# A change to a kernel

A Trainium2 kernel in raw Bass. Each change is traced through the code before it is run; then its result is given, and at the end why.

## The inputs

From the reference program:

~~~python
D_MODEL = 1024
BATCH = 1
SEQ = 512
DEPTH = 1
CHUNK = 64
QBLK = 128
A_QBLK = CHUNK
HEAD_DIM = 64
A_HEADS = 8
A_DIM = A_HEADS * HEAD_DIM
IDX_HEADS = 8
IDX_DIM = 64
TOPK_MAX = 256
B_HEADS = 8
B_DIM = B_HEADS * HEAD_DIM
C_HEADS = 4
C_HEAD_DIM = 128
C_DIM = C_HEADS * C_HEAD_DIM
N_MEM = 256
N_BRANCH = 3
D_FF = ((8 * D_MODEL // 3 + 255) // 256) * 256
REL_BUCKETS = 32
REL_MAX_DIST = 128
EPS = 1e-6
SPLIT_SIZES = (A_DIM, A_DIM, A_DIM, IDX_HEADS * IDX_DIM, IDX_DIM, IDX_HEADS,
               B_DIM, B_DIM, B_DIM, C_DIM, N_BRANCH * D_MODEL)
N_IN = sum(SPLIT_SIZES)
DEPTH_2 = 2
N_A = DEPTH_2 // 2
N_B = DEPTH_2 - N_A
PLE_DIM = 256
ROPE_THETA = 10000.0
A_HEADS_2 = 4
A_DQK = 128
A_DV = 256
A_QK = A_HEADS_2 * A_DQK
A_VW = A_HEADS_2 * A_DV
A_CONV = 4
A_CHUNK = 64
A_COLS = 2 * A_QK + 3 * A_VW + 2 * A_HEADS_2
B_KV_HEADS = 4
B_HD = 128
DILATED_GROUPS = ((128, 1), (512, 4), (2048, 16))
B_GROUPS = len(DILATED_GROUPS)
B_QW = B_GROUPS * B_KV_HEADS * B_HD
def setup_inputs(seed=0):
    out = dict(first_inputs(seed))
    for name, value in second_inputs(seed + 1).items():
        if name != "x":
            out[name + "_2"] = value
    return out
def setup_inputs(seed=0):
    import zlib
    import numpy as np
    out = dict(_drawn_inputs(seed))
    spreads = {}
    factors = {'b_gate': 8.0,
     'g_mem': 8.0,
     'g_mix_post': 3.319,
     'g_ffn_pre': 3.147,
     'g_ffn_post': 4.719,
     'hnorm_a_2': 3.598,
     'norm_kv_2': 8.0,
     'knorm_2': 8.0,
     'norm_b_2': 8.0,
     'qnorm_b_2': 8.0,
     'ple_norm_2': 7.307}
    for name, (base, spread) in spreads.items():
        noise = np.random.default_rng([zlib.crc32(name.encode()), seed]).standard_normal(out[name].shape)
        drawn = base * np.exp(spread * noise) if base else spread * noise
        out[name] = __import__('jax').numpy.asarray(drawn.astype(out[name].dtype))
    for name, factor in factors.items():
        out[name] = (out[name] * factor).astype(out[name].dtype)
    return out
~~~

## The kernel

This version passes the check below. Parts that the changes do not touch are left out, as marked.

~~~python
from contextlib import ExitStack
import math
import numpy as np
import concourse.bass as bass
from concourse import mybir
F32 = mybir.dt.float32
F32R = mybir.dt.float32r
ALU = mybir.AluOpType
ACT = mybir.ActivationFunctionType
AX_X = mybir.AxisListType.X
ds = bass.ds
P = 128
S = 512
NT = S // P
D = 1024
KD = D // P
SLAB = 2048
HALF = 512
N_MEM = 256
# ... lines 20 to 23 left out
BUCKETS = 32
SPAN = 640
# ... lines 26 to 37 left out
BASE, EV_A, EV_V, COUNT = {}, {}, {}, dict(STAGES)
# ... lines 39 to 41 left out
        BASE[name], EV_A[name], EV_V[name] = g, a, v
# ... lines 43 to 55 left out
SCALED = {"mem": 0, "x": 2, "ffn": 6, "a2": 10, "g0": 14, "kv3": 18, "g1": 22}
PIECES = {"post": 2, "fpost": 2, "g0": 4, "kv3": 4, "g1": 4}
WHOLE_ORDER = {"wout": 0, "ffn_out": 1, "pp0": 2, "pp1": 3}
V_GAIN = {n: 8 * i for i, n in enumerate(["x", "mem", "ffn", "a2", "kv3", "b3", "g0", "g1"])}
V_BGATE, V_CONV, V_HEAD, V_ROWS = 64, 88, 120, 128
# ... lines 61 to 63 left out
PACK = 1280
ROW_AT = [0, 128, 384, 768]
def constants():
    p, f = np.arange(P)[:, None], np.arange(P)[None, :]
    sq = np.zeros((P, len(SQ), P), np.float32)
# ... lines 69 to 72 left out
    sq[:, SQ["mmask"]] = np.where(p <= f, 0.0, NEG)
    sq[:, SQ["adm"]] = np.where((p < 64) & (f >= 64), FILL, 0.0)
    rel = (np.arange(SPAN) - 511).astype(np.int32)
    n = np.abs(rel)
# ... lines 77 to 83 stand in the diff
    q, k = p, np.arange(4 * P)[None, :] - 3 * P
    dil = np.zeros((P, 256 + 512 + 512), np.float32)
    dist = q - k
    dil[:, 0:256] = np.where((dist >= 0) & (dist <= 128), 0.0, NEG)[:, 256:]
    for i, r in ((0, 4), (1, 16)):
        dil[:, 256 + 512 * i:768 + 512 * i] = np.where((dist >= 0) & (dist % r == 0), 0.0, NEG)
    pick = np.zeros((4, 4, P), np.float32)
    for h in range(4):
        pick[h, h] = 1.0
    return {"c_sq": sq.reshape(P, -1), "c_onehot": onehot, "c_rope": rope, "c_dil": dil,
# ... lines 94 to 97 left out
BESIDE_A, RATE_A = [("bqk", s) for s in range(4)], 2
# ... lines 99 to 106 left out
def over_slabs(eng, stage, body, first=0, count=None, unroll=2):
# ... lines 108 to 119 left out
def _program(nc, A, ctx):
# ... lines 121 to 126 left out
    def sem(name):
        return ctx.enter_context(nc.semaphore(name))
    resid = place("resid", 0, NT * D)
    R3 = resid[:].rearrange("p (t d) -> p t d", t=NT)
    raw = place("raw", 16, 2 * SLAB)
    w_hi = place("w_hi", 32, 2 * SLAB, F32R)
    w_lo = place("w_lo", 48, 2 * SLAB, F32R)
    h_hi = place("h_hi", 64, KD * S, F32R)
    h_lo = place("h_lo", 80, KD * S, F32R)
# ... lines 136 to 167 left out
    ROW = NT * D
    junk = arena("junk", 88, D)
    xs = arena("xs", 0, ROW)
    xs_mem = arena("xs_mem", 40, 2 * D)
    mem_rows = arena("mem_rows", 32, 2 * D)
    vec_rows = arena("vec_rows", 48, P)
    memT_hi = arena("memT_hi", 72, KD * N_MEM, F32R)
    memT_lo = arena("memT_lo", 80, KD * N_MEM, F32R)
    cqT = arena("cqT", 0, 4 * S)
    yc_hi, yc_lo = arena("yc_hi", 0, 4 * S, F32R), arena("yc_lo", 8, 4 * S, F32R)
    mkT, mv = arena("mkT", 64, 4 * N_MEM), arena("mv", 68, 2 * HALF)
# ... lines 179 to 181 left out
    masks, work = arena("masks", 48, PACK), arena("work", 53, PACK)
# ... lines 183 to 191 left out
    onehot = arena("onehot", 54, SPAN, parts=BUCKETS)
    rel_sb = arena("rel_sb", 57, 8, parts=BUCKETS)
    bias_row = arena("bias_row", 60, SPAN, parts=8)
    bias = arena("bias", 66, 8 * S)
    offset = [arena(f"offset{a}", 53 + 2 * a, S) for a in range(2)]
# ... lines 197 to 219 left out
    k3, v3 = arena("k3", 16, NT * HALF), arena("v3", 24, NT * HALF)
    k3T, z3T = arena("k3T", 32, 4 * S), arena("z3T", 40, 4 * S)
    q3 = [arena(f"q3{g}", 48 + 8 * g, NT * HALF) for g in range(3)]
    q3T = arena("q3T", 0, 12 * S)
    rope_gc, rope_gs = arena("rope_gc", 72, NT * P), arena("rope_gs", 74, NT * P)
    rope_t = arena("rope_t", 76, HALF)
    rope_u = arena("rope_u", 82, HALF)
    prob3 = [arena(f"prob3{a}", 64 + 6 * a, 3 * S) for a in range(4)]
    prob3T = [place(f"prob3T{a}", 80 + 2 * a, S) for a in range(2)]
    prob_y = place("prob_y", 84, S)
# ... lines 230 to 236 stand in the diff
    slab_in = [sem("slab_in0"), sem("slab_in1")]
    hi_made, lo_made, slab_used = sem("hi_made"), sem("lo_made"), sem("slab_used")
    ev_a, ev_v = sem("emptied_by_scalar"), sem("emptied_by_vector")
    raw_init = sem("raw_init")
    t_done, t_hi, t_lo = sem("transposed"), sem("transposed_hi"), sem("transposed_lo")
    n_sq, n_ms, n_rs, n_xs = sem("norm_sumsq"), sem("norm_meansq"), sem("norm_rstd"), sem("norm_scaled")
    r_tile, r_cols, tile_done = sem("resid_tile_updated"), sem("resid_cols_updated"), sem("whole_tile_done")
    chain_v, chain_a = sem("vector_chain"), sem("scalar_chain")
    col_made, bias_mm, bias_row_made = sem("col_made"), sem("bias_mm"), sem("bias_row_made")
    x_mm, x_relu, x_acc = sem("index_mm"), sem("index_relu"), sem("index_acc")
    at_log, at_neg, at_exp, at_norm = sem("logits"), sem("logits_negated"), sem("exponents"), sem("probs")
    at_tr, at_trc, at_out, at_hi, at_lo = (sem(n) for n in ("probs_T", "probs_T_copied", "attn_out", "attn_hi", "attn_lo"))
    selected = sem("selected")
    sums_made, st_sl = sem("sums_constants"), sem("stick_sp_lo")
    at_y = sem("attn_bank_read")
    mask_made, offset_made = sem("masks_made"), sem("offset_made")
    st_z, st_ln, st_sp, st_r, st_a, st_am, st_pv, st_hi, st_lo = (sem(n) for n in (
        "stick_z", "stick_ln", "stick_sp", "stick_r", "stick_a", "stick_masked", "stick_pv", "stick_hi", "stick_lo"))
    cv, cv_sig = sem("conv_done"), sem("conv_sig")
    merge_step, ffn_step = sem("merge_step"), sem("ffn_step")
    lo_merged, lo_ffn, cv_mul = sem("merged_lo_made"), sem("ffn_lo_made"), sem("conv_first_silu")
    iw_T, iw_made = sem("index_weights_T"), sem("index_weights")
    m_abs, m_rows, m_colT, m_cols = (sem(n) for n in ("gate_rows_ln", "gate_rows", "gate_cols_T", "gate_cols"))
    m_s, m_e, m_em, m_w, m_out, m_h, m_ss, m_ms, m_rs, m_y = (sem(n) for n in (
        "mlstm_s", "mlstm_decay", "mlstm_masked", "mlstm_w", "mlstm_out", "mlstm_h", "mlstm_ss", "mlstm_ms", "mlstm_rs", "mlstm_y"))
    v1_ones = sem("v1_ones")
    rp_ms, rp_rs, rp_done, rp_T, rp_Tc = (sem(n) for n in ("rope_ms", "rope_rs", "rope_done", "rope_T", "rope_T_copied"))
    out_done = sem("out_done")
# ... lines 265 to 276 left out
    def squares_no(norm, t, pre):
        return SQUARES[norm] + (2 * t + 3 if t < NT - 1 else 2 * NT) if pre else SQUARES[norm] + max(1, 2 * t)
    weights = {n: A[n] for n in A}
    w_in = weights["w_in"]
# ... lines 281 to 304 stand in the diff
        def columns(w, c0, rows=D, width=256):
            kt = rows // P
            def pieces(slot, s, j):
                dst = slot_of(raw, slot, kt * width).rearrange("p (k c) -> p k c", k=kt)
                src = w[:, ds(c0 + width * j, width)].rearrange("(k p) c -> p k c", p=P)
                return [(dst[:, q:q + kt // 2], src[:, q:q + kt // 2]) for q in (0, kt // 2)]
            return pieces
        def full_rows(w):
            def pieces(slot, s, j):
                return [(slot_of(raw, slot)[:, q * D:(q + 1) * D], w[ds(256 * j + q * P, P), :]) for q in range(2)]
            return pieces
        def index_pieces(slot, s, j):
# ... lines 317 to 324 stand in the diff
        load("iq", columns(w_in, C_IQ))
        load("aqk", columns(w_in, C_AQ))
        load("av", columns(w_in, C_AV))
        load("bqk", columns(w_in, C_BQ))
        load("bv", columns(w_in, C_BV))
        with sp.Fori(0, KD // 2) as i:
            for s in range(6):
# ... lines 332 to 334 left out
                sp.wait_ge(lo_made, g - 1)
                sp.dma_start(slot_of(raw, slot, KD * P).rearrange("p (k c) -> p k c", k=KD),
                             w_in[:, ds(C_GATE + branch * D + col0, P)].rearrange("(k p) c -> p k c", p=P)).then_inc(slab_in[slot], 16)
                sp.dma_start(slot_of(raw, slot, 12 * P)[:, KD * P:].rearrange("p (k c) -> p k c", k=4),
                             up[:, ds(col0, P)].rearrange("(k p) c -> p k c", p=P)).then_inc(slab_in[slot], 16)
        load("wout", full_rows(A["w_out"]))
        def ffn_pieces(slot, s, j):
            dst = slot_of(raw, slot).rearrange("p (b k c) -> p b k c", b=2, k=KD)
            return [(dst[:, b], A["w_ffn_in"][:, ds(b * D_FF + j * P, P)].rearrange("(k p) c -> p k c", p=P)) for b in range(2)]
        load("ffn_in", ffn_pieces)
        load("ffn_out", full_rows(A["w_ffn_out"]))
        def gate_pieces(slot, s, j):
            dst = slot_of(raw, slot, KD * P).rearrange("p (k c) -> p k c", k=KD)
            return [(dst[:, :, 32 * b:32 * b + 4], A["w_in_a_2"][:, 4096 + 4 * b:4100 + 4 * b].rearrange("(k p) c -> p k c", p=P))
                    for b in range(2)]
        load("gt2", gate_pieces)
        load("qk2", columns(A["w_in_a_2"], 0))
        load("v2", columns(A["w_in_a_2"], 1024))
        load("o2", columns(A["w_in_a_2"], 2048))
        load("z2", columns(A["w_in_a_2"], 3072))
        load("wout2", columns(A["w_out_a_2"], 0))
        load("pp0", full_rows(A["w_ple_2"][0]))
        load("pg0", columns(A["w_ple_gate_2"][0], 0))
        load("kv3", columns(A["w_kv_2"], 0))
        load("q3", columns(A["w_in_b_2"], 0))
        load("z3", columns(A["w_in_b_2"], 3 * HALF))
        load("wout3", columns(A["w_out_b_2"], 0, rows=HALF))
        load("pp1", full_rows(A["w_ple_2"][1]))
        load("pg1", columns(A["w_ple_gate_2"][1], 0))
        for j in range(4):
            c = slice(256 * j, 256 * j + 256)
            sp.wait_ge(r_cols, 4 + j + 1)
            sp.dma_start(A["out"].rearrange("(t p) d -> p t d", p=P)[:, :, c], R3[:, :, c]).then_inc(out_done, 16)
# ... lines 368 to 374 stand in the diff
                pool.wait_ge(hi_made, g + 1)
                pool.tensor_tensor(slot_of(w_lo, slot), slot_of(raw, slot), slot_of(w_hi, slot).bitcast(F32),
                                   ALU.subtract).then_inc(lo_made, 1)
            n = g1 - g0
            if n >= 4:
                with pool.Fori(0, n // 2) as i:
                    for s in range(2):
                        one(g0 + s + 2 * i, (g0 + s) % 2)
                if n % 2:
                    one(g1 - 1, (g1 - 1) % 2)
            else:
                for g in range(g0, g1):
                    one(g, g % 2)
        def lo_quarter(g, quarter):
            c = slice((g % 2) * SLAB + quarter * SLAB // 4, (g % 2) * SLAB + (quarter + 1) * SLAB // 4)
            pool.wait_ge(hi_made, g + 1)
            ins = pool.tensor_tensor(w_lo[:, c], raw[:, c], w_hi[:, c].bitcast(F32), ALU.subtract)
# ... lines 392 to 394 left out
        def root(norm, width=NT, first=0):
            c = slice(NT * NORMS[norm] + first, NT * NORMS[norm] + first + width)
# ... lines 397 to 403 left out
                    root(pre, 1, t - 1)
            root(pre, 1, NT - 1)
        def keep_causal(buf, done, strict):
            for part in diagonals(buf):
# ... lines 408 to 418 stand in the diff
            h, t = divmod(u, 4)
# ... lines 420 to 426 stand in the diff
                lo_quarter(BASE["bqk"] + s + 1, quarter)
        split_lo(BASE["bv"] + 1, BASE["gate"] + 1)
        for h in range(8):
            pool.wait_ge(st_a, h + 1)
# ... lines 431 to 433 left out
        split_lo(BASE["gate"] + 2, BASE["ffn_in"] + 1)
        roots_of_tiles("post", "ffn")
        split_lo(BASE["ffn_in"] + 1, BASE["gt2"] + 1)
        roots_of_tiles("fpost", "a2")
        split_lo(BASE["gt2"] + 1, BASE["wout2"] + 1)
# ... lines 439 to 461 left out
    def _(pe):
        def mm(out, lhsT, rhs, start, stop, **kw):
            return pe.matmul(out, lhsT, rhs, start=start, stop=stop, **kw)
        def mm3(out, l_hi, l_lo, r_hi, r_lo, start, stop):
            mm(out, l_hi, r_hi, start, False)
            mm(out, l_hi, r_lo, False, False)
            return mm(out, l_lo, r_hi, False, stop)
        def transposes(name, rows, tiles, tok_tiles=NT, first=0):
            scaled = SCALED.get(name)
            for k in range(first, first + tiles):
                n = TR[name] + k
                if n >= 4:
                    pe.wait_ge(t_lo, n - 3)
                if name == "y2":
                    pe.wait_ge(m_y, k // 2 + 1)
                for t in range(tok_tiles):
                    if k == 0 and scaled is not None:
                        pe.wait_ge(n_xs, scaled + t + 1)
                    ins = pe.transpose(banks[:, 4 + n % 4, t * P:(t + 1) * P], rows(t)[:, k * P:(k + 1) * P], const("ident"))
                ins.then_inc(t_done, 1)
        def wait_slab(stage, i, s, j, unroll=2):
            g, slot, _ = at(BASE[stage], i, s, unroll)
            for ev, table, share in ((ev_a, EV_A, 0), (ev_v, EV_V, 1)):
                if stage in WHOLE or SHARES.get(stage, (1, 1))[share] == 0:
                    pe.wait_ge(ev, table[stage])
                elif BASE[stage] + s >= 2:
# ... lines 488 to 496 stand in the diff
                    transposes(name, rows, 1, tok_tiles, k + 4)
            return ready
        def rows_of(buf):
            return lambda t: buf[:, t * D:(t + 1) * D]
        def slabs_after(ready, stage, body, first, count):
            if ready is not None:
                body(0, 0, 0, ready)
                over_slabs(pe, stage, body, 1, (COUNT[stage] if count is None else count) - 1)
            else:
                over_slabs(pe, stage, body, first, count)
        def gemm_T(stage, x_hi, x_lo, kt=KD, tok=S, first=0, count=None, after=None):
            def body(i, s, j, ready=None):
                slot = wait_slab(stage, i, s, j)
                hi = slot_of(w_hi, slot).rearrange("p (k c) -> p k c", k=kt)
                lo = slot_of(w_lo, slot).rearrange("p (k c) -> p k c", k=kt)
                for b in range(2):
                    for k in range(kt):
                        if b == 0 and ready is not None:
                            ready(k)
                        ins = mm3(banks[:, 2 * slot + b, 0:tok], hi[:, k, b * P:(b + 1) * P], lo[:, k, b * P:(b + 1) * P],
                                  x_hi[:, k * tok:(k + 1) * tok], x_lo[:, k * tok:(k + 1) * tok], k == 0, k == kt - 1)
                ins.then_inc(slab_used, 1)
            slabs_after(after, stage, body, first, count)
        def gemm_rows(stage, x_hi, x_lo, kt=KD, tok=S, width=256, first=0, count=None, after=None, between=None):
            def body(i, s, j, ready=None):
                slot = wait_slab(stage, i, s, j)
                hi = slot_of(w_hi, slot, kt * width).rearrange("p (k c) -> p k c", k=kt)
                lo = slot_of(w_lo, slot, kt * width).rearrange("p (k c) -> p k c", k=kt)
                tiles = tok // P
                for t in range(tiles):
                    b, c = divmod(t, tiles // 2)
                    if between is not None and t == 1:
                        between()
                    for k in range(kt):
                        at_ = slice(k * tok + t * P, k * tok + (t + 1) * P)
                        if t == 0 and ready is not None:
                            ready(k)
                        ins = mm3(banks[:, 2 * slot + b, c * width:(c + 1) * width], x_hi[:, at_], x_lo[:, at_],
                                  hi[:, k, :], lo[:, k, :], k == 0, k == kt - 1)
                ins.then_inc(slab_used, 1)
            slabs_after(after, stage, body, first, count)
        pe.wait_ge(ld_const, 16)
# ... lines 539 to 551 stand in the diff
            make(u).then_inc(at_log, 1)
        def attn_transposes(u, src, ntiles):
            pe.wait_ge(at_norm, u + 1)
            if u >= 1:
# ... lines 556 to 559 left out
        def products_beside(beside, rate, step):
            for n in range(rate * step, min(rate * (step + 1), 2 * KD * len(beside))):
# ... lines 562 to 565 left out
                hi, lo = (slot_of(w, slot).rearrange("p (k c) -> p k c", k=KD) for w in (w_hi, w_lo))
                ins = mm3(banks[:, 2 * slot + b, :], hi[:, k, b * P:(b + 1) * P], lo[:, k, b * P:(b + 1) * P],
                          h_hi[:, k * S:(k + 1) * S], h_lo[:, k * S:(k + 1) * S], k == 0, k == KD - 1)
# ... lines 569 to 602 left out
        for t in range(1, NT):
            for h in range(8):
# ... lines 605 to 608 left out
                rows = slice(64 * (h % 2), 64 * (h % 2) + 64)
                mm(banks[:, 4 + n % 4, 0:(t + 1) * P], iqT[rows, (h // 2) * S + t * P:(h // 2) * S + (t + 1) * P],
                   ikT[rows, 0:(t + 1) * P], True, True).then_inc(x_mm, 1)
# ... lines 612 to 614 left out
        pe.wait_ge(ev_a, EV_A["bqk"])
        pe.wait_ge(ev_v, EV_V["bqk"])
        pe.wait_ge(x_relu, 24)
        def a_logits(u):
            h, t = divmod(u - U_A, 4)
            rows = slice(64 * (h % 2), 64 * (h % 2) + 64)
# ... lines 621 to 641 left out
        def gate_slab(i, s):
            slot = wait_slab("gate", i, s, s + 6 * i, 6)
            hi, lo = (slot_of(w, slot, 12 * P).rearrange("p (k c) -> p k c", k=12) for w in (w_hi, w_lo))
# ... lines 645 to 652 left out
        def stick_z_mm(h):
            rows = slice(64 * (h % 2), 64 * (h % 2) + 64)
# ... lines 655 to 706 left out
        def gemm_whole(stage, x_hi, x_lo, ready=None):
            n = COUNT[stage]
            for s in range(n):
                slot = wait_slab(stage, 0, s, s)
                hi, lo = (slot_of(w, slot).rearrange("p (q d) -> p q d", q=2) for w in (w_hi, w_lo))
# ... lines 712 to 724 left out
        def body_ffn(i, s, j, ready=None):
            slot = wait_slab("ffn_in", i, s, j)
            for b in range(2):
                hi, lo = (slot_of(w, slot).rearrange("p (b k c) -> p b k c", b=2, k=KD) for w in (w_hi, w_lo))
# ... lines 729 to 736 left out
        def body_gt(i, s, j, ready=None):
            slot = wait_slab("gt2", i, s, j)
            hi, lo = (slot_of(w, slot, KD * P).rearrange("p (k c) -> p k c", k=KD) for w in (w_hi, w_lo))
# ... lines 740 to 750 left out
        for n, row in enumerate((a_row, em_row)):
# ... lines 752 to 758 left out
        for step in range(4 + 1):
            if step < 4:
# ... lines 761 to 763 left out
                mm(banks[:, 3, :], pick[0:4, h * P:(h + 1) * P], m_row[:], True, True).then_inc(m_s, 1)
# ... lines 765 to 840 left out
    def _(act):
        act.dma_start(rel_sb[:], A["rel_bias"]).then_inc(ld_onehot, 16)
        act.dma_start(onehot[:], A["c_onehot"]).then_inc(ld_onehot, 16)
# ... lines 844 to 848 left out
        def split_hi(i, stage, s, unroll=2):
# ... lines 850 to 855 left out
            act.activation(slot_of(w_hi, slot), slot_of(raw, slot), ACT.Copy).then_inc(hi_made, 1)
        def each_slab(stage, empty, first=0, count=None, unroll=2, split_first=True):
            def body(i, s, j, split=True):
                if split:
                    split_hi(i, stage, s, unroll)
                g, slot, _ = at(BASE[stage], i, s, unroll)
                if empty is not None:
                    act.wait_ge(slab_used, g + 1)
                    empty(i, s, j, slot)
            if split_first:
                over_slabs(act, stage, body, first, count, unroll)
            else:
                body(0, 0, 0, False)
                over_slabs(act, stage, body, 1, (COUNT[stage] if count is None else count) - 1, unroll)
        def to_T(dst, tok=S, scale=1.0, shift=0):
            def empty(i, s, j, slot):
                act.activation(dst[:, ds((2 * j + shift) * tok, tok)], banks[:, 2 * slot, 0:tok], ACT.Copy, scale=scale).then_inc(ev_a, 1)
            return empty
        def to_rows(dst, width, tiles=NT):
            rows = dst[:].rearrange("p (t d) -> p t d", d=width)
            def empty(i, s, j, slot):
                act.activation(rows[:, 0:tiles // 2, ds(256 * j, 256)],
                               banks[:, 2 * slot, 0:128 * tiles].rearrange("p (t c) -> p t c", c=256), ACT.Copy).then_inc(ev_a, 1)
            return empty
        def sigmoid_T(dst):
            def empty(i, s, j, slot):
                act.activation(dst[:, ds(2 * j * S, 2 * S)], flat[:, 1024 * slot:1024 * slot + 1024], ACT.Sigmoid).then_inc(ev_a, 1)
            return empty
        def sigmoid_rows(dst):
            rows = dst[:].rearrange("p (t d) -> p t d", d=D)
            def empty(i, s, j, slot):
                act.activation(rows[:, :, ds(256 * j, 256)], flat[:, 1024 * slot:1024 * slot + 1024].rearrange("p (t c) -> p t c", c=256),
# ... lines 888 to 891 left out
        def squares(norm, t, src):
            act.activation(junk[:], src, ACT.Square, accum_out=sum_at(norm, t)).then_inc(n_sq, 1)
            act.wait_ge(n_sq, SQUARES[norm] + t + 1)
        def square_columns(norm, j):
            for t in range(NT):
                ins = act.activation(junk[:, 256 * t:256 * t + 256], R3[:, t, 256 * j:256 * j + 256], ACT.Square, accum_out=sum_at(norm, t, j))
            ins.then_inc(n_sq, 1)
            act.wait_ge(n_sq, SQUARES[norm] + j + 1)
# ... lines 900 to 907 stand in the diff
                act.activation(dst[:, k * tok:(k + 1) * tok], banks[:, 4 + n % 4, 0:tok], ACT.Copy, scale=scale).then_inc(t_hi, 1)
        def exponents(u, buf, n):
            act.wait_ge(at_neg, u + 1)
            act.activation(buf[:, 0:n], buf[:, 0:n], ACT.Exp, bias=negmax[:, word_of(u):word_of(u) + 1], scale=-1.0,
                           accum_out=total[:, word_of(u):word_of(u) + 1]).then_inc(at_exp, 1)
        def copy_probs(u, dst, n, tr=None):
            act.wait_ge(at_tr, u + 1)
            if u >= 2:
# ... lines 916 to 938 stand in the diff
        act.dma_start(gain_row[:], A["g_mix_post"].partition_broadcast(P)).then_inc(ld_gain, 16)
        for b in range(2):
            act.dma_start(gate_bias[0:4, b:b + 1], A["b_gate_a_2"][4 * b:4 * b + 4].rearrange("(h o) -> h o", o=1)).then_inc(ld_gates, 16)
        def beside(slabs, rate, step, empty):
# ... lines 943 to 949 left out
        for step in range(16 + LAG_OUT):
            if step < 16:
                exponents(U_C + step, prob[(U_C + step) % 4], N_MEM)
            if 0 <= step - LAG_T < 16:
                u = U_C + step - LAG_T
                copy_probs(u, probT[u % 2], N_MEM)
# ... lines 956 to 960 left out
        each_slab("aqk", to_T(aqkT, scale=0.125), 0, 1)
        n = 0
        for t in range(1, NT):
            for h in range(8):
                act.wait_ge(x_mm, n + 1)
                if n >= 2:
                    act.wait_ge(x_acc, n - 1)
                act.activation(relu[:, (n % 2) * S:(n % 2) * S + (t + 1) * P], banks[:, 4 + n % 4, 0:(t + 1) * P], ACT.Relu,
                               scale=0.125).then_inc(x_relu, 1)
# ... lines 970 to 976 stand in the diff
        empty_a = {("bqk", s): to_T(bqkT, scale=0.125 if s < 2 else 1.0) for s in range(4)}
        for step in range(32 + LAG_OUT):
            if step < 32:
                exponents(U_A + step, prob[(U_A + step) % 4], (step % 4 + 1) * P)
# ... lines 981 to 988 left out
        each_slab("bv", to_rows(bv, HALF), 0, 1)
        split_hi(0, "bv", 1)
        act.preload_act_table_set("natural_log_exp_and_others")
        for step in range(8 + 2):
            if step < 8:
# ... lines 994 to 1000 left out
                act.activation(e[:], e[:], ACT.Ln, bias=1.0).then_inc(st_ln, 1)
# ... lines 1002 to 1017 left out
        def gate_of(i, s, j, slot):
            act.wait_ge(ev_v, EV_V["gate"] + j - 1)
            ft = 2 * i + s // 3
            act.activation(gate[slot][:], banks[:, 2 * slot, :], ACT.Sigmoid,
                           bias=col[:, ds(V_BGATE + KD * (s % 3) + ft, 1)]).then_inc(ev_a, 1)
# ... lines 1023 to 1033 left out
        def projection_squares(stage, post, pre):
            for step in range(NT + 1):
# ... lines 1036 to 1042 left out
                if step:
                    act.wait_ge(r_tile, NT * (stage == "ffn_out") + step)
                    act.activation(junk[:], R3[:, step - 1], ACT.Square, accum_out=sum_at(pre, step - 1)).then_inc(n_sq, 1)
# ... lines 1046 to 1074 left out
        act.activation(nf_row[:], nf_row[:], ACT.Ln, bias=1.0).then_inc(m_abs, 1)
# ... lines 1076 to 1090 left out
        for step in range(4 + 2):
            if step < 4:
# ... lines 1093 to 1096 left out
                for kt in range(NT):
                    ins = act.activation(decay[h % 2][:, TILE_AT[kt]:TILE_AT[kt] + TILE_N[kt]], banks[:, 3, kt * P:], ACT.Exp,
                                         bias=a_col[:, 4 * kt + h:4 * kt + h + 1], scale=-1.0)
# ... lines 1100 to 1147 left out
        for group in range(4):
            if group < 3:
                rows = q3[group][:].rearrange("p (t d) -> p t d", t=NT)
# ... lines 1151 to 1156 left out
            for h in range(4):
                n = 4 * group + h
                dst = k3T[:, h * S:(h + 1) * S] if group == 0 else q3T[:, (n - 4) * S:(n - 3) * S]
                act.wait_ge(rp_T, n + 1)
                act.activation(dst, banks[:, 4 + n % 4, :], ACT.Copy).then_inc(rp_Tc, 1)
        load_p(1)
        transposed_hi("p1", 2, None, pT_hi)
        for step in range(16 + LAG_OUT):
            if step < 16:
# ... lines 1166 to 1173 left out
                act.activation(rest, rest, ACT.Exp, bias=negmax[:, b + 2:b + 3], scale=-1.0, accum_out=total[:, b + 1:b + 2]).then_inc(at_exp, 1)
# ... lines 1175 to 1179 left out
    def _(dve):
# ... lines 1181 to 1185 left out
        def each_slab(stage, empty, first=0, count=None):
            def body(i, s, j):
                g, slot, _ = at(BASE[stage], i, s)
                dve.wait_ge(slab_used, g + 1)
                empty(i, s, j, slot)
            over_slabs(dve, stage, body, first, count)
        def to_T(dst, tok=S, scale=1.0):
            def empty(i, s, j, slot):
                dve.tensor_scalar(dst[:, ds((2 * j + 1) * tok, tok)], banks[:, 2 * slot + 1, 0:tok], scale, None, ALU.mult).then_inc(ev_v, 1)
            return empty
        def to_rows(dst, width, tiles=NT):
            rows = dst[:].rearrange("p (t d) -> p t d", d=width)
            def empty(i, s, j, slot):
                dve.tensor_copy(rows[:, tiles // 2:tiles, ds(256 * j, 256)],
                                banks[:, 2 * slot + 1, 0:128 * tiles].rearrange("p (t c) -> p t c", c=256)).then_inc(ev_v, 1)
            return empty
        def add_rows(stage):
            def empty(i, s, j, slot):
                for b in range(2):
                    part = R3[:, 2 * b:2 * b + 2, ds(256 * j, 256)]
# ... lines 1206 to 1209 left out
        def mean_squares(norm, tiles=NT, first=0):
            m = NORMS[norm]
            c = slice(NT * m + first, NT * m + first + tiles)
            pieces = sumsq[:, 4 * c.start:4 * c.stop].rearrange("p (t c) -> p t c", c=4)[:, :, 0:PIECES.get(norm, 1)]
            if norm not in ("post", "ffn", "fpost", "a2"):
                dve.wait_ge(n_sq, SQUARES[norm] + (4 if norm in ("g0", "kv3", "g1") else tiles))
            link(dve.tensor_reduce(meansq[:, c], pieces, AX_X, ALU.add))
            dve.tensor_scalar(meansq[:, c], meansq[:, c], 1.0 / D, EPS, ALU.mult, ALU.add).then_inc(n_ms, 1)
            means[0] += 1
            return means[0]
        def root_of(norm, t):
            return rstd[:, NT * NORMS[norm] + t:NT * NORMS[norm] + t + 1]
        def scaled_rows(norm, root_no, src, dst, tiles=NT):
# ... lines 1223 to 1230 stand in the diff
                dve.scalar_tensor_tensor(out=lo[:, k * tok:(k + 1) * tok], in0=banks[:, 4 + n % 4, 0:tok], scalar=scale,
                                         in1=hi[:, k * tok:(k + 1) * tok].bitcast(F32), op0=ALU.mult, op1=ALU.subtract).then_inc(t_lo, 1)
        def normalise(u, buf, n):
            dve.wait_ge(at_exp, u + 1)
            b = word_of(u)
            link(dve.reciprocal(inverse[:, b:b + 1], total[:, b:b + 1]))
            dve.tensor_scalar(buf[:, 0:n], buf[:, 0:n], inverse[:, b:b + 1], None, ALU.mult).then_inc(at_norm, 1)
        def output_lo(count, bank, hi, lo, k):
            dve.wait_ge(at_hi, count)
            dve.tensor_tensor(lo[:, k * S:(k + 1) * S], bank, hi[:, k * S:(k + 1) * S].bitcast(F32), ALU.subtract).then_inc(at_lo, 1)
# ... lines 1241 to 1256 stand in the diff
            for stage, s in slabs_finished(slabs, rate, step):
                dve.wait_ge(slab_used, BASE[stage] + s + 1)
                empty[stage, s](0, s, s, (BASE[stage] + s) % 2)
        def index_weights(i, s, j, slot):
            dve.tensor_scalar(iw_row[:], banks[0:8, 2 * slot + 1, :], 8.0 ** -0.5, None, ALU.mult).then_inc(ev_v, 1)
        empty_c = {("ik", 0): index_weights, ("iq", 0): to_T(iqT), ("iq", 1): to_T(iqT)}
        for step in range(16 + LAG_OUT):
            if step < 16:
# ... lines 1265 to 1268 left out
                dve.tensor_scalar(prob[u % 4][:, 0:N_MEM], banks[:, 4 + u % 2, 0:N_MEM], -scale_c, None, ALU.mult, ALU.min,
                                  accum_out=negmax[:, word_of(u):word_of(u) + 1]).then_inc(at_neg, 1)
            if 1 <= step <= 16:
                normalise(U_C + step - 1, prob[(U_C + step - 1) % 4], N_MEM)
# ... lines 1273 to 1281 left out
        dve.wait_ge(ld_const, 16)
# ... lines 1283 to 1302 left out
        dve.wait_ge(bias_out, 16)
# ... lines 1304 to 1371 left out
        with dve.Fori(0, KD // 2) as i:
            for s in range(6):
# ... lines 1374 to 1376 left out
                dst = summed if branch == 0 else term
                dve.tensor_tensor(dst[:], gate[slot][:], banks[:, 2 * slot + 1, :], ALU.mult).then_inc(ev_v, 1)
# ... lines 1379 to 1382 left out
                if branch == 2:
                    hi, lo = merged_hi[:, ds(ft * S, S)], merged_lo[:, ds(ft * S, S)]
                    dve.tensor_copy(hi, summed[:]).then_inc(merge_step, 1)
                    dve.wait_ge(merge_step, 3 * ft + 3)
                    dve.tensor_tensor(lo, summed[:], hi.bitcast(F32), ALU.subtract).then_inc(lo_merged, 1)
                    dve.wait_ge(lo_merged, ft + 1)
        def projection(stage, post, pre, gains_loaded, tiles_before):
# ... lines 1390 to 1411 left out
            for t in range(NT):
# ... lines 1413 to 1415 left out
                dve.tensor_scalar(xs[:, t * D:(t + 1) * D], R3[:, t], root_of(pre, t), None, ALU.mult).then_inc(n_xs, 1)
        projection("wout", "post", "ffn", 16, 0)
        transposed_lo("ffn", KD, V_GAIN["ffn"], h_hi, h_lo)
        def ffn_product(i, s, j, slot):
# ... lines 1420 to 1424 left out
            hi, lo = f_hi[:, ds(j * S, S)], f_lo[:, ds(j * S, S)]
            dve.tensor_copy(hi, ff_prod[:]).then_inc(ffn_step, 1)
            dve.wait_ge(ffn_step, 2 * j + 2)
            dve.tensor_tensor(lo, ff_prod[:], hi.bitcast(F32), ALU.subtract).then_inc(lo_ffn, 1)
# ... lines 1429 to 1515 left out
        def gated_addition(out_stage, g_name, gate_stage, plain_stage):
# ... lines 1517 to 1526 left out
            for j in range(4):
# ... lines 1528 to 1530 left out
                dve.tensor_tensor(R3[:, :, c], R3[:, :, c], gates[:, :, c], ALU.add).then_inc(r_cols, 1)
# ... lines 1532 to 1590 left out
        for step in range(16 + LAG_OUT):
# ... lines 1592 to 1617 left out
            if (step - LAG_OUT) % 4 == 3 and step >= LAG_OUT:
                h = (step - LAG_OUT) // 4
                y, hi, lo = prob_y[:], y3_hi[:, h * S:(h + 1) * S], y3_lo[:, h * S:(h + 1) * S]
# ... lines 1621 to 1624 left out
                dve.tensor_tensor(lo, y, hi.bitcast(F32), ALU.subtract).then_inc(at_lo, 1)
# ... lines 1626 to 1657 left out
~~~

## The check

Each version is built for the chip and then run in the instruction-level simulator with its race detector on. The run must end, and the outputs must be finite and agree with the reference within bounds. A version can fail by a data race, a semaphore race, a deadlock, NaN or inf, wrong values, a read of memory that it has not written, or a refusal by the build. The simulator fills memory that was never written with NaN and refuses most reads of bytes that still belong to an earlier tile.

## Change 1, to the kernel above

~~~diff
--- before.py
+++ after.py
@@ -77,7 +77,7 @@
     ratio = np.log(np.maximum(n, 1).astype(np.float32) / np.float32(8)) / np.float32(math.log(16)) * np.float32(8)
     large = np.minimum(8 + ratio.astype(np.float32).astype(np.int32), 15)
     bucket = np.where(rel > 0, 16, 0) + np.where(n < 8, n, large)
-    onehot = (np.arange(BUCKETS)[:, None] == bucket[None, :]).astype(np.float32)
+    onehot = (np.arange(BUCKETS)[:, None] == bucket[None, ::-1]).astype(np.float32)
     inv = np.float32(10000.0) ** (-np.arange(0, 128, 2, dtype=np.float32) / np.float32(128))
     ang = np.arange(S, dtype=np.float32)[:, None] * inv[None, :]
     rope = np.stack([np.cos(ang), np.sin(ang)], 1).astype(np.float32)
@@ -230,7 +230,7 @@
     y3_hi, y3_lo = arena("y3_hi", 48, 4 * S, F32R), arena("y3_lo", 56, 4 * S, F32R)
     banks = ctx.enter_context(nc.psum_tensor("banks", [P, 8, 512], F32))
     flat = banks[:].rearrange("p b n -> p (b n)")
-    scratch = nc.dram_tensor("bias_scratch", (8, P, SPAN), F32, kind="Internal")
+    scratch = nc.dram_tensor("bias_scratch", (8, SPAN), F32, kind="Internal")
     ld_x, ld_mem, ld_vec, ld_const = sem("ld_x"), sem("ld_mem"), sem("ld_vec"), sem("ld_const")
     ld_onehot, bias_out, ld_bias, ld_gain, ld_p = (sem(n) for n in ("ld_onehot", "bias_out", "ld_bias", "ld_gain", "ld_p"))
     ld_gates, ld_late = sem("ld_gates"), sem("ld_late")
@@ -281,24 +281,14 @@
     block = ctx.enter_context(nc.Block())
     @block.sync
     def _(sp):
-        sp.dma_start(mem_rows[:].rearrange("p (t d) -> p t d", t=2), A["mem"].rearrange("(t p) d -> p t d", p=P)).then_inc(ld_mem, 16)
+        for t in range(2):
+            sp.dma_start(mem_rows[:, t * D:(t + 1) * D], A["mem"][t * P:(t + 1) * P, :]).then_inc(ld_mem, 16)
         sp.dma_start(sq[:], A["c_sq"]).then_inc(ld_const, 16)
-        row = 0
-        for v in (A["g_mix_pre"], A["g_mem"], A["g_ffn_pre"], A["norm_a_2"], A["norm_kv_2"], A["norm_b_2"],
-                  A["ple_norm_2"][0], A["ple_norm_2"][1], A["b_gate"]):
-            n = v.shape[0] // P
-            sp.dma_start(vec_rows[row:row + n, :], v.rearrange("(k p) -> k p", p=P)).then_inc(ld_vec, 16)
-            row += n
-        for rows, v in ((slice(V_CONV, V_CONV + 16), A["conv_a_2"][0:2]), (slice(V_CONV + 16, V_HEAD), A["conv_a_2"][2:4])):
-            sp.dma_start(vec_rows[rows, :], v.rearrange("j (k p) -> (j k) p", p=P)).then_inc(ld_vec, 16)
-        sp.dma_start(vec_rows[V_HEAD:V_ROWS, :], A["hnorm_a_2"].rearrange("(k p) -> k p", p=P)).then_inc(ld_vec, 16)
         def load(stage, pieces, first=0, count=None, unroll=2):
             def body(i, s, j):
                 g, slot, _ = at(BASE[stage], i, s, unroll)
                 if BASE[stage] + s >= 2:
                     sp.wait_ge(lo_made, g - 1)
-                else:
-                    sp.wait_ge(raw_init, 1)
                 for dst, src in pieces(slot, s, j):
                     sp.dma_start(dst, src).then_inc(slab_in[slot], 16)
             over_slabs(sp, stage, body, first, count, unroll)
@@ -317,8 +307,19 @@
             dst = slot_of(raw, slot).rearrange("p (k c) -> p k c", k=KD)
             return [(dst[:, :, 64:136], w_in[:, C_IK:C_IK + 72].rearrange("(k p) c -> p k c", p=P)),
                     (dst[:, :, 0:64], w_in[:, C_IK:C_IK + 64].rearrange("(k p) c -> p k c", p=P))]
-        load("mk", columns(A["w_mem_kv"], 0))
-        sp.dma_start(R3, A["x"].rearrange("(t p) d -> p t d", p=P)).then_inc(ld_x, 16)
+        load("mk", columns(A["w_mem_kv"], 0), 0, 1)
+        row = 0
+        for v in (A["g_mix_pre"], A["g_mem"], A["g_ffn_pre"], A["norm_a_2"], A["norm_kv_2"], A["norm_b_2"],
+                  A["ple_norm_2"][0], A["ple_norm_2"][1], A["b_gate"]):
+            n = v.shape[0] // P
+            sp.dma_start(vec_rows[row:row + n, :], v.rearrange("(k p) -> k p", p=P)).then_inc(ld_vec, 16)
+            row += n
+        for rows, v in ((slice(V_CONV, V_CONV + 16), A["conv_a_2"][0:2]), (slice(V_CONV + 16, V_HEAD), A["conv_a_2"][2:4])):
+            sp.dma_start(vec_rows[rows, :], v.rearrange("j (k p) -> (j k) p", p=P)).then_inc(ld_vec, 16)
+        sp.dma_start(vec_rows[V_HEAD:V_ROWS, :], A["hnorm_a_2"].rearrange("(k p) -> k p", p=P)).then_inc(ld_vec, 16)
+        load("mk", columns(A["w_mem_kv"], 0), 1, 1)
+        for t in (0, 2):
+            sp.dma_start(R3[:, t:t + 2], A["x"][t * P:(t + 2) * P, :].rearrange("(t p) d -> p t d", p=P)).then_inc(ld_x, 16)
         load("mv", columns(A["w_mem_kv"], HALF))
         load("cq", columns(w_in, C_CQ))
         load("ik", index_pieces)
@@ -368,7 +369,6 @@
         sp.wait_ge(out_done, 64)
     @block.gpsimd
     def _(pool):
-        pool.memset(raw[:], 0.0).then_inc(raw_init, 1)
         pool.memset(half_neg[:], -0.5).then_inc(raw_init, 1)
         def split_lo(g0, g1):
             def one(g, slot):
@@ -408,11 +408,13 @@
                 ins = pool.affine_select(out=part, in_=part, pattern=[[0, 2], [1, P]], compare_op=ALU.is_gt if strict else ALU.is_ge,
                                          fill=0.0, base=0, channel_multiplier=-1)
             ins.then_inc(done, 1)
-        pool.wait_ge(raw_init, 2)
+        pool.wait_ge(raw_init, 1)
         root("mem", 2)
-        split_lo(0, BASE["mv"] + 1)
+        pool.wait_ge(n_xs, SCALED["mem"] + 2)
+        split_lo(0, BASE["mk"] + 2)
         root("x")
-        split_lo(BASE["mv"] + 1, BASE["bqk"] + 1)
+        pool.wait_ge(n_xs, SCALED["x"] + NT)
+        split_lo(BASE["mk"] + 2, BASE["bqk"] + 1)
         pool.wait_ge(mask_made, 1)
         pool.wait_ge(ld_bias, 16)
         for u in range(32):
@@ -420,7 +422,7 @@
             n = (t + 1) * P
             if u >= 2:
                 pool.wait_ge(at_neg, 16 + u - 1)
-            pool.tensor_tensor(offset[u % 2][:, 0:n], bias[:, h * S + S - n:(h + 1) * S], masks[:, ROW_AT[t]:ROW_AT[t] + n],
+            pool.tensor_tensor(offset[u % 2][:, 0:n], bias[:, h * S:(h + 1) * S][:, 0:n][:, ::-1], masks[:, ROW_AT[t]:ROW_AT[t] + n],
                                ALU.add).then_inc(offset_made, 1)
             s, quarter = u // 8, u % 8 - 2
             if 0 <= quarter < 4:
@@ -488,9 +490,9 @@
                     pe.wait_ge(ev, table[stage] + j - 1)
             pe.wait_ge(lo_made, g + 1)
             return slot
-        def transposed_ahead(name, rows, tok_tiles=NT):
+        def transposed_ahead(name, rows, tok_tiles=NT, begun=False):
             def ready(k):
-                if k == 0:
+                if k == 0 and not begun:
                     transposes(name, rows, 4, tok_tiles)
                 pe.wait_ge(t_lo, TR[name] + k + 1)
                 if k + 4 < KD:
@@ -539,13 +541,16 @@
         pe.wait_ge(ld_vec, 16 * N_VEC)
         pe.transpose(banks[:, 7, 0:P], vec_rows[:], const("ident")).then_inc(col_made, 1)
         pe.wait_ge(ld_onehot, 32)
-        mm(banks[0:8, 5, 0:512], rel_sb[:], onehot[:, 0:512], True, True)
-        mm(banks[0:8, 6, 0:SPAN - 512], rel_sb[:], onehot[:, 512:SPAN], True, True).then_inc(bias_mm, 1)
+        mm(banks[0:8, 2, 0:512], rel_sb[:], onehot[:, 0:512], True, True)
+        mm(banks[0:8, 3, 0:SPAN - 512], rel_sb[:], onehot[:, 512:SPAN], True, True).then_inc(bias_mm, 1)
+        pe.wait_ge(col_made, 2)
+        gemm_T("mk", memT_hi, memT_lo, tok=N_MEM, count=1, after=transposed_ahead("mem", rows_of(xs_mem), 2))
         pe.wait_ge(bias_row_made, 1)
-        pe.wait_ge(col_made, 2)
-        gemm_T("mk", memT_hi, memT_lo, tok=N_MEM, after=transposed_ahead("mem", rows_of(xs_mem), 2))
-        gemm_rows("mv", memT_hi, memT_lo, tok=N_MEM)
-        gemm_T("cq", h_hi, h_lo, after=transposed_ahead("x", rows_of(xs)))
+        gemm_T("mk", memT_hi, memT_lo, tok=N_MEM, first=1, count=1)
+        gemm_rows("mv", memT_hi, memT_lo, tok=N_MEM, first=0, count=1)
+        transposes("x", rows_of(xs), 4)
+        gemm_rows("mv", memT_hi, memT_lo, tok=N_MEM, first=1, count=1)
+        gemm_T("cq", h_hi, h_lo, after=transposed_ahead("x", rows_of(xs), begun=True))
         def attn_logits(u, make):
             if u >= 2:
                 pe.wait_ge(at_neg, u - 1)
@@ -900,8 +905,8 @@
         def load_p(layer):
             act.wait_ge(slab_used, BASE[("wout2", "wout3")[layer]])
             act.dma_start(p_rows[:].rearrange("p (t d) -> p t d", t=NT), A["p_2"][layer].rearrange("(t p) d -> p t d", p=P)).then_inc(ld_p, 16)
-        def transposed_hi(name, tiles, gain, dst, tok=S):
-            for k in range(tiles):
+        def transposed_hi(name, tiles, gain, dst, tok=S, first=0):
+            for k in range(first, tiles):
                 n = TR[name] + k
                 act.wait_ge(t_done, n + 1)
                 scale = 1.0 if gain is None else col[:, gain + k:gain + k + 1]
@@ -916,23 +921,25 @@
                 act.wait_ge(at_out, u - 1)
             act.activation(dst[:, 0:n], banks[:, 6, 0:n], ACT.Copy).then_inc(at_trc, 1)
         U_C, U_A, U_D = 0, 16, 48
-        act.wait_ge(ld_mem, 16)
         for t in range(2):
+            act.wait_ge(ld_mem, 16 * (t + 1))
             squares("mem", t, mem_rows[:, t * D:(t + 1) * D])
         act.wait_ge(slab_in[0], 32)
         act.activation(slot_of(w_hi, 0), slot_of(raw, 0), ACT.Copy).then_inc(hi_made, 1)
         split_hi(0, "mk", 0)
-        act.wait_ge(bias_row_made, 1)
-        act.dma_start(scratch.ap(), bias_row[:].unsqueeze(1).broadcast_to([8, P, SPAN])).then_inc(bias_out, 16)
         act.wait_ge(col_made, 2)
         transposed_hi("mem", KD, V_GAIN["mem"], memT_hi, N_MEM)
+        act.wait_ge(bias_row_made, 1)
+        act.dma_start(scratch.ap(), bias_row[:]).then_inc(bias_out, 16)
+        for t in range(NT):
+            act.wait_ge(ld_x, 16 * (t // 2 + 1))
+            squares("x", t, R3[:, t])
         each_slab("mk", to_T(mkT, N_MEM), split_first=False)
-        act.wait_ge(ld_x, 16)
-        for t in range(NT):
-            squares("x", t, R3[:, t])
-        each_slab("mv", to_rows(mv, HALF, 2))
+        each_slab("mv", to_rows(mv, HALF, 2), 0, 1)
+        transposed_hi("x", 4, V_GAIN["x"], h_hi)
+        each_slab("mv", to_rows(mv, HALF, 2), 1, 1)
         split_hi(0, "cq", 0)
-        transposed_hi("x", KD, V_GAIN["x"], h_hi)
+        transposed_hi("x", KD, V_GAIN["x"], h_hi, first=4)
         each_slab("cq", to_T(cqT), split_first=False)
         act.dma_start(rope[:].rearrange("p (t c) -> p t c", t=NT), A["c_rope"].rearrange("(t p) b c -> p t (b c)", p=P)).then_inc(ld_late, 16)
         act.dma_start(pick[0:4, :], A["c_pick"]).then_inc(ld_late, 16)
@@ -970,7 +977,7 @@
                 n += 1
         act.wait_ge(x_acc, 24)
         act.wait_ge(bias_out, 16)
-        act.dma_start(bias[:].rearrange("p (h j) -> p h j", h=8), bass.AP(scratch, P - 1, [[SPAN - 1, P], [P * SPAN, 8], [1, S]])).then_inc(ld_bias, 16)
+        act.dma_start(bias[:].rearrange("p (h j) -> p h j", h=8), bass.AP(scratch, 1, [[1, P], [SPAN, 8], [1, S]])).then_inc(ld_bias, 16)
         each_slab("aqk", to_T(aqkT, scale=0.125), 1, 1)
         each_slab("aqk", to_T(aqkT), 2, 2)
         each_slab("av", to_rows(av, HALF))
@@ -1223,8 +1230,8 @@
             dve.wait_ge(n_rs, root_no)
             for t in range(tiles):
                 dve.tensor_scalar(dst[:, t * D:(t + 1) * D], src[:, t * D:(t + 1) * D], root_of(norm, t), None, ALU.mult).then_inc(n_xs, 1)
-        def transposed_lo(name, tiles, gain, hi, lo, tok=S):
-            for k in range(tiles):
+        def transposed_lo(name, tiles, gain, hi, lo, tok=S, first=0):
+            for k in range(first, tiles):
                 n = TR[name] + k
                 dve.wait_ge(t_hi, n + 1)
                 scale = 1.0 if gain is None else col[:, gain + k:gain + k + 1]
@@ -1241,16 +1248,18 @@
         U_C, U_A, U_D = 0, 16, 48
         dve.wait_ge(col_made, 1)
         dve.tensor_copy(col[:], banks[:, 7, 0:P]).then_inc(col_made, 1)
-        dve.wait_ge(bias_mm, 1)
-        dve.tensor_copy(bias_row[:, 0:512], banks[0:8, 5, 0:512])
-        dve.tensor_copy(bias_row[:, 512:SPAN], banks[0:8, 6, 0:SPAN - 512]).then_inc(bias_row_made, 1)
         mem_root = mean_squares("mem", 2)
         scaled_rows("mem", mem_root, mem_rows, xs_mem, 2)
+        dve.wait_ge(bias_mm, 1)
+        dve.tensor_copy(bias_row[:, 0:512], banks[0:8, 2, 0:512])
+        dve.tensor_copy(bias_row[:, 512:SPAN], banks[0:8, 3, 0:SPAN - 512]).then_inc(bias_row_made, 1)
         transposed_lo("mem", KD, V_GAIN["mem"], memT_hi, memT_lo, N_MEM)
+        scaled_rows("x", mean_squares("x"), resid, xs)
         each_slab("mk", to_T(mkT, N_MEM))
-        scaled_rows("x", mean_squares("x"), resid, xs)
-        each_slab("mv", to_rows(mv, HALF, 2))
-        transposed_lo("x", KD, V_GAIN["x"], h_hi, h_lo)
+        each_slab("mv", to_rows(mv, HALF, 2), 0, 1)
+        transposed_lo("x", 4, V_GAIN["x"], h_hi, h_lo)
+        each_slab("mv", to_rows(mv, HALF, 2), 1, 1)
+        transposed_lo("x", KD, V_GAIN["x"], h_hi, h_lo, first=4)
         each_slab("cq", to_T(cqT))
         scale_c = 128.0 ** -0.5
         def beside(slabs, rate, step, empty):
~~~

### Trace

1. The hunks, in order.
   - `onehot` columns reversed.
   - `scratch` shrinks from (8, P, SPAN) to (8, SPAN).
   - SP: `mem` goes as two DMAs on `ld_mem`. The vector rows move behind the first `mk` slab. `x` goes as two DMAs on `ld_x`. The `raw_init` wait is dropped.
   - Pool: memset of `raw` removed, wait becomes `raw_init` 1, two `n_xs` waits added, `offset` reads `bias` backwards.
   - PE: `begun` flag, bias product moves from banks 5, 6 to 2, 3, and four `x` transposes go between the `mv` slabs.
   - ACT: `first=` argument, new order, waits `16 * (t + 1)` and `16 * (t // 2 + 1)`, new AP for `bias`.
   - DVE: matching reorder.

2. Bias values. The old AP gave bias[p, j] = row[127 - p + j], read at j = 512 - n + f, hence row[639 - n - p + f]. The new stored row is reversed, stored[i] = row[639 - i]. The new AP gives stored[1 + p + j], read at j = n - 1 - f, hence row[639 - 1 - p - n + 1 + f] = row[639 - n - p + f]. The two agree. The largest index is 1 + 127 + 511 = 639 < 640, so no row runs over. The Pool operand has an innermost step of -1 within one partition row. The printed lines show no rule against it, and dim 0 still steps one row.

3. Does removing the `raw` memset expose unwritten bytes? `index_pieces` fills columns 0:136 of 256. With `mk`, `mv` and `cq` two slabs each, `ik` is slab 6, slot 0. Slot 0 was filled whole by `mk` slab 0 (8 * 256 = 2048 words). `gate_pieces` comes later still. The remainder is finite old data, not NaN. `half_neg` now supplies the single `raw_init` increment, which meets `pool.wait_ge(raw_init, 1)`.

4. PSUM for the bias product. It writes banks 2, 3. `mk` slab 0 uses banks 0, 1 (`2 * slot + b`) and the `mem` transposes use 4 to 7. Slab 1 writes 2, 3, after `pe.wait_ge(bias_row_made, 1)`, and DVE increments that with its second copy, issued after the first on a strict FIFO. Bank 7 holds the vector transpose, and `col_made` 2 is awaited before the `mem` transposes. No bank is reused early.

5. Could the new Pool waits close a cycle? `n_xs` 2 comes from DVE `scaled_rows("mem")`, which needs `n_sq` from ACT and Pool's `root("mem")`, both ahead. Pool then splits slabs 0, 1, and PE runs slab 0. ACT finishes `transposed_hi("mem")`, finds `bias_row_made` set (DVE copied before `transposed_lo`), and does the `x` squares. DVE's `mean_squares("x")` then releases Pool's `root("x")`, and DVE raises `n_xs` to 2 + 4 = 6. Pool proceeds to `mv`. SP's `mv` load waits `lo_made` 1, already given. No cycle.

6. Middle trip, the `mv` slabs. PE: slab 2, four `x` transposes (n = 8 to 11 if TR["x"] = 8, waiting `t_lo` 5 to 8), slab 3, `cq`. ACT: `mv` slab 0, four `transposed_hi`, `mv` slab 1, split, the last four. DVE follows the same order. With `begun=True`, `ready(0)` skips the first four and issues tile 4; `ready(3)` issues tile 7. Each tile is made once. `h_hi` has no earlier reader in the printed lines. `xs` at arena 0 to 16 is disjoint from `mkT` at 64, `mv` at 68, `mem_rows` at 32 and `xs_mem` at 40, so writing it before `mk` is emptied hits nothing live. `slabs_after` with `count=1` passes 0 to `over_slabs`, whose body is left out; the printed callers do not decide that case.

7. Is each new intermediate DMA wait tied to one DMA? SP issues
   `for t in range(2): sp.dma_start(mem_rows[:, t * D:(t + 1) * D], ...).then_inc(ld_mem, 16)`
   with no wait between. ACT does `act.wait_ge(ld_mem, 16 * (t + 1))`, and at t = 0 it reads `mem_rows[:, 0:D]` after 16. Both DMAs are in flight. The Trainium skill's DMA page says a DMA's 16 is the sum of increments from engines that finish independently, that two DMAs through one queue are not ordered by issue, and that two in flight on one semaphore can fill each other's count. For instance, 12 increments of the first and 4 of the second give 16 while part of the first is missing. Nothing else orders ACT after the first transfer.

8. The same test on `x`: two DMAs back to back, each `.then_inc(ld_x, 16)`, and ACT at t = 0 waits 16 and squares `R3[:, 0]`; t = 2 waits 32. The value 16 is again reachable from both transfers. The 32 waits are sound, being the sum of all.

9. Do the older waits rest on the same habit? `slab_in[slot]` has two DMAs per slab and ACT's printed wait is 32, the total. The next load of that slot waits `lo_made`, after the previous slab was consumed, so two slabs never share the count in flight. `ld_onehot` is awaited at 32 of 32, `ld_vec` at `16 * N_VEC`, `out_done` at 64. The old `ld_mem` and `ld_x` had one DMA each. The printed waits on shared DMA semaphores ask for totals, so the partial thresholds are new here.

10. Could a later line cover it? `squares` reads immediately after its wait, and no SP wait precedes the second DMA. DVE's read of `mem_rows` follows both squares, hence total 32, and is safe. Only ACT's first `mem` row and the first two `x` tiles are exposed.

11. Weighing. Bias arithmetic, banks, slot order and the deadlock question close. The open fault is the partial wait on `ld_mem`, met first, then `ld_x`. Each threshold can be met by increments of either DMA on any schedule, since nothing orders the pair, so a race detector is likely to report the semaphore before any wrong value appears. What could rescue it is a simulator that treats same-queue DMAs as completing in order. The forecast is a semaphore race at ACT's `ld_mem` wait.

Verdict before the run: it fails with a semaphore race (chance of passing: 27 in 100).

### Result

The version failed with a semaphore race.

~~~text
SemaphoreRace: Activation (I-9068) waits for semaphore $101 ld_mem >= 16, which can be met by SP (I-183) (incremented it to 16) and also by SP (I-184) (incremented it to 32): on hardware the wait may pass after either.
~~~

## Trying a fix

Step 7 found this: I-183 and I-184 are the two `mem_rows` DMAs, and I-9068 is ACT's `ld_mem` wait at t = 0. Step 8's `ld_x` waits have the same slip. Each half needs its own semaphore; waiting for totals would lose the early start.

~~~diff
--- before.py
+++ after.py
@@ -233,4 +233,5 @@
     scratch = nc.dram_tensor("bias_scratch", (8, SPAN), F32, kind="Internal")
     ld_x, ld_mem, ld_vec, ld_const = sem("ld_x"), sem("ld_mem"), sem("ld_vec"), sem("ld_const")
+    mem_landed, x_landed = (ld_mem, sem("ld_mem_second")), (ld_x, sem("ld_x_second"))
     ld_onehot, bias_out, ld_bias, ld_gain, ld_p = (sem(n) for n in ("ld_onehot", "bias_out", "ld_bias", "ld_gain", "ld_p"))
     ld_gates, ld_late = sem("ld_gates"), sem("ld_late")
@@ -283,5 +284,5 @@
     def _(sp):
         for t in range(2):
-            sp.dma_start(mem_rows[:, t * D:(t + 1) * D], A["mem"][t * P:(t + 1) * P, :]).then_inc(ld_mem, 16)
+            sp.dma_start(mem_rows[:, t * D:(t + 1) * D], A["mem"][t * P:(t + 1) * P, :]).then_inc(mem_landed[t], 16)
         sp.dma_start(sq[:], A["c_sq"]).then_inc(ld_const, 16)
         def load(stage, pieces, first=0, count=None, unroll=2):
@@ -320,5 +321,5 @@
         load("mk", columns(A["w_mem_kv"], 0), 1, 1)
         for t in (0, 2):
-            sp.dma_start(R3[:, t:t + 2], A["x"][t * P:(t + 2) * P, :].rearrange("(t p) d -> p t d", p=P)).then_inc(ld_x, 16)
+            sp.dma_start(R3[:, t:t + 2], A["x"][t * P:(t + 2) * P, :].rearrange("(t p) d -> p t d", p=P)).then_inc(x_landed[t // 2], 16)
         load("mv", columns(A["w_mem_kv"], HALF))
         load("cq", columns(w_in, C_CQ))
@@ -923,5 +924,5 @@
         U_C, U_A, U_D = 0, 16, 48
         for t in range(2):
-            act.wait_ge(ld_mem, 16 * (t + 1))
+            act.wait_ge(mem_landed[t], 16)
             squares("mem", t, mem_rows[:, t * D:(t + 1) * D])
         act.wait_ge(slab_in[0], 32)
@@ -933,5 +934,5 @@
         act.dma_start(scratch.ap(), bias_row[:]).then_inc(bias_out, 16)
         for t in range(NT):
-            act.wait_ge(ld_x, 16 * (t // 2 + 1))
+            act.wait_ge(x_landed[t // 2], 16)
             squares("x", t, R3[:, t])
         each_slab("mk", to_T(mkT, N_MEM), split_first=False)
~~~

Each of the four DMAs now raises its own semaphore to 16, so each wait names one transfer. DVE reads `mem_rows` and `resid` only after all squares of that norm, hence after both halves. Two semaphores are added, likely within the 256 on the core, of which some are reserved. The main risks are a left-out line that waits on `ld_x` or `ld_mem`, and a fault of the reordering that this race hid. Chance of passing: 82 in 100.

The patched version passed the check.

The run confirms that separate semaphores for the halves of `mem` and of `x` clear the report, and that the reordering passes the check with them; the patched version was not run on a chip. The patch cures the fault and gives up no overlap, at the cost of two more semaphores. No run tested the `ld_x` hunk alone. The forecast's risk of a left-out wait on `ld_x` or `ld_mem` is a guess at lines not shown; the check reported none.

## Why change 1 failed

A wait for a count proves the transfers it counts complete only if every other increment of that semaphore is ordered after the wait or after the increments that it counts; here the second DMA's increments are ordered after neither. The rule comes from the message and from the Trainium skill's DMA page: a DMA's 16 is a sum of increments from engines that finish independently. A chip would be at risk too: the same page records stale reads on trn2 from this sharing, removed by one semaphore per in-flight buffer. The kernel before the change put one DMA on each of these two semaphores and awaited its whole 16.

The trace in hindsight. Step 7 decided it, and the message confirms its pair and threshold. Step 8's second case, `ld_x`, is the same fault by the same rule. No run showed its report, since the first race ended the failing run, and the patched version removes it as well.

Step 6 leaned on left-out lines: `over_slabs` with a count of 0, and `TR["x"]` taken as 8. The patched version keeps the reordering, the reversed `bias` read in Pool, the smaller `scratch` and the dropped `raw` memset, and it passed, so none of these fails the check. The pass does not show the left-out values themselves, and it settles nothing about the chip.

To carry over. When one load is split into several DMAs so that a consumer can start on the first part, check that no wait asks for less than the total of a semaphore the parts share while they are in flight together; a partial count does not say which transfer landed.
